# A change to a kernel

A Trainium2 kernel in raw Bass. Each change is traced through the code before it is run; then its result is given, and at the end why.

## The inputs

From the reference program:

~~~python
D_MODEL = 1024
BATCH = 1
SEQ = 512
DEPTH = 2
NSA_HEADS = 8
NSA_GROUPS = 2
NSA_HPG = NSA_HEADS // NSA_GROUPS
NSA_DK = 64
NSA_DV = 64
CMP_BLOCK = 32
CMP_STRIDE = 16
SLC_BLOCK = 64
N_SELECT = 16
WINDOW = 512
MLA_HEADS = 8
MLA_NOPE = 64
MLA_ROPE = 32
MLA_V = 64
MLA_Q_RANK = 384
MLA_KV_RANK = 256
ROPE_THETA = 10000.0
D_FF = 2816
N_MOD = 9
Q_BLOCK = 128
NORM_EPS = 1e-6
IN_SPLITS = (
    NSA_HEADS * NSA_DK,
    NSA_GROUPS * NSA_DK,
    NSA_GROUPS * NSA_DV,
    NSA_GROUPS * NSA_DK,
    NSA_GROUPS * NSA_DV,
    NSA_GROUPS * NSA_DK,
    NSA_GROUPS * NSA_DV,
    3 * NSA_HEADS,
    MLA_Q_RANK,
    MLA_KV_RANK,
    MLA_ROPE,
    2 * D_MODEL,
)
IN_TOTAL = sum(IN_SPLITS)
DEPTH_2 = 1
N_BRANCH = 4
BRANCH_WIDTH = 512
ML_HEADS = 4
ML_DK = 128
ML_DV = 128
FX_HEADS = 4
FX_DH = 128
LRU_WIDTH = 512
LRU_BLOCKS = 8
LRU_BLOCK = 64
CONV_WIDTH = 4
LRU_C = 8.0
GLA_HEADS = 4
GLA_DK = 64
GLA_DV = 128
GLA_RANK = 16
GLA_TAU = 16.0
D_FF_2 = 4 * D_MODEL
CHUNK = 64
def setup_inputs(seed=0):
    out = dict(first_inputs(seed))
    for name, value in second_inputs(seed + 1).items():
        if name != "x":
            out[name + "_2"] = value
    return out
def setup_inputs(seed=0):
    import zlib
    import numpy as np
    out = dict(_drawn_inputs(seed))
    spreads = {}
    factors = {'mla_q_norm': 8.0, 'mla_kv_norm': 3.878, 'fx_qnorm_g_2': 2.933, 'fx_knorm_g_2': 2.751}
    for name, (base, spread) in spreads.items():
        noise = np.random.default_rng([zlib.crc32(name.encode()), seed]).standard_normal(out[name].shape)
        drawn = base * np.exp(spread * noise) if base else spread * noise
        out[name] = __import__('jax').numpy.asarray(drawn.astype(out[name].dtype))
    for name, factor in factors.items():
        out[name] = (out[name] * factor).astype(out[name].dtype)
    return out
~~~

## The kernel

This version passes the check below. Parts that the changes do not touch are left out, as marked.

~~~python
S = 512
DM = 1024
FF1 = 22
FF2 = 32
NRAW = 5
NW = 3
AHEAD = 2
CHUNK_FF = 11
def chunks(n, step):
    return [(a, min(step, n - a)) for a in range(0, n, step)]
def plan():
    t, side = [], []
# ... lines 13 to 17 left out
    def pair(n0, c0, n1, c1):
        t.append((n0, 0, 8, c0 * 128, 128, True))
        t.append((n1, 0, 8, c1 * 128, 128, True))
    def ffn(g, u, d, nf, ahead=False):
        for a, n in chunks(nf, CHUNK_FF):
            for j in range(a, a + n):
                if ahead and j < 4:
# ... lines 25 to 33 stand in the diff
                        fm(u, 8, j)
            for m in range(8):
                for k0, nk in chunks(n, 8):
# ... lines 37 to 84 left out
        for m in range(8):
            fm("zg", 8, 8 * n + m)
    def merge(n):
# ... lines 88 to 94 stand in the diff
    merge(0)
    for c in range(8):
        fm("zfx", 8, c)
# ... lines 98 to 115 left out
def columns():
    at, n = {}, 0
# ... lines 118 to 123 left out
        at[name] = (n, w)
        n += w
    return at, n
class Signal:
    def __init__(self, sem):
        self.sem, self.n, self.at, self.counted = sem, 0, {}, False
    def up(self, *keys, frees=None):
        self.n += 1
        for k in keys + ((("free", frees),) if frees else ()):
            if self.counted:
                assert self.at[k] >= self.n, k
            else:
                self.at[k] = self.n
        return self.sem, 1
    def mark(self, key):
        assert not self.counted or self.at[key] == self.n, key
        self.at[key] = self.n
    def now(self):
        return self.sem, self.n
    def __getitem__(self, key):
        return self.sem, self.at[key] if self.counted else 0
# ... lines 145 to 147 left out
    def wait_ge(self, sem, n):
        if self.seen.get(sem.name, 0) < n:
            self.seen[sem.name] = n
            if self.eng is not None:
                self.eng.wait_ge(sem, n)
# ... lines 153 to 161 left out
    def get(self, name, k0, c0):
        t = self.todo[self.i]
        assert (t[0], t[1], t[3]) == (name, k0, c0), (t, name, k0, c0)
        self.i += 1
        return self.i - 1
class Clock:
    def __init__(self, n):
        self.n, self.m, self.k, self.done = n, 0, 0, []
    def step(self):
        at = (self.m, self.k)
# ... lines 172 to 186 left out
def program(nc, A, OUT):
# ... lines 188 to 191 left out
    MUL, ADD, SUB, MAX, MIN = ALU.mult, ALU.add, ALU.subtract, ALU.max, ALU.min
    todo = plan()
    cols, ncol = columns()
    slot, before, split = {}, {}, [i for i, t in enumerate(todo) if t[5]]
# ... lines 196 to 201 left out
    def sb(ctx, name, shape, dt=F32):
        return ctx.enter_context(nc.sbuf_tensor(f"s_{name}", shape, dt))
    ps = [top.enter_context(nc.psum_tensor(f"ps{i}", [128, 512], F32)) for i in range(8)]
    cst = sb(top, "cst", [128, ncol])
    x = sb(top, "x", [128, 8, 512])
    raw = [sb(top, f"raw{i}", [128, 1024]) for i in range(NRAW)]
    wh = [sb(top, f"wh{i}", [128, 1024], F32R) for i in range(NW)]
    wl = [sb(top, f"wl{i}", [128, 1024], F32R) for i in range(NW)]
    uh = sb(top, "uh", [128, 8, 512], F32R)
    ul = sb(top, "ul", [128, 8, 512], F32R)
    acc = sb(top, "acc", [128, 512])
    tmp = [sb(top, f"tmp{i}", [128, 512]) for i in range(4)]
    mod = sb(top, "mod", [128, 144])
    small = sb(top, "small", [128, 96])
    with ExitStack() as c:
# ... lines 217 to 219 left out
        more = sb(c, "more", [128, 512])
# ... lines 221 to 246 left out
    with ExitStack() as c:
        merged = sb(c, "merged", [128, 8, 512])
        bh, bl = sb(c, "bh", [128, 4, 512], F32R), sb(c, "bl", [128, 4, 512], F32R)
        sg = sb(c, "sg", [128, 8, 512])
        bgh = sb(c, "bgh", [128, 32])
# ... lines 252 to 257 stand in the diff
            lcol = sb(d, "lcol", [128, 4, 4])
            lv = sb(d, "lv", [128, 4, 512])
            lE = [sb(d, f"lE{i}", [128, 512]) for i in range(4)]
        with ExitStack() as d:
# ... lines 262 to 285 left out
    def col(name, i=0, n=1):
        a, w = cols[name]
        assert i + n <= w
        return cst[:, a + i:a + i + n]
# ... lines 290 to 310 left out
    def sem(name):
        return top.enter_context(nc.semaphore(name))
# ... lines 313 to 317 left out
    s_pe, s_act, s_dve, s_pool = (Signal(sem(n)) for n in ("pe_done", "act_done", "dve_done", "pool_done"))
# ... lines 319 to 325 left out
    bank_of = {}
    def bank(g):
        return ps[bank_of[g]]
# ... lines 329 to 334 left out
    def tensor_engine(pe, TE):
        tiles = Tiles(todo)
        ring = [list(range(8)), 0]
        in_bank, gate_now = {}, {}
        def take(g, b=None):
            if b is None:
                b = ring[0][ring[1] % len(ring[0])]
                ring[1] += 1
            last = in_bank.get(b)
            in_bank[b] = g
            bank_of[g] = b
            if last is not None:
                for s in (s_act, s_dve):
                    if ("free", last) in s.at:
                        pe.wait_ge(*s["free", last])
            return ps[b]
        def get(name, k0, c0):
            i = tiles.get(name, k0, c0)
            if todo[i][5]:
                pe.wait_ge(*s_lo["lo", i])
            else:
                pe.wait_ge(*landed(i))
            return i
# ... lines 358 to 361 left out
        def three(o, i, k, h, l, first, last):
            TE.matmul(o, w_hi(i, k), h, start=first, stop=False)
            TE.matmul(o, w_lo(i, k), h, start=False, stop=False)
            return TE.matmul(o, w_hi(i, k), l, start=False, stop=last)
        def fm(g, name, nk, c, h, l, key, k0=0, r0=0):
            o = take(g)
            for a, n in chunks(nk, 8):
                i = get(name, k0 + a, c * 128)
                for j in range(n):
                    k = a + j
                    pe.wait_ge(*s_dve[(*key, r0 + k)])
# ... lines 373 to 375 left out
        def fm_pair(g0, n0, c0, g1, n1, c1, key):
            i0, i1 = get(n0, 0, c0 * 128), get(n1, 0, c1 * 128)
            o0, o1 = take(g0), take(g1)
            for k in range(8):
                pe.wait_ge(*s_dve[(*key, k)])
                a = three(o0[:, :], i0, k, uh[:, k, :], ul[:, k, :], k == 0, k == 7)
# ... lines 382 to 387 stand in the diff
                i = get(name, k0, 0)
                for b in range(4):
                    o = os[b][:, 0:w]
                    for j in range(n):
                        k = k0 + j
                        pe.wait_ge(*s_dve[(*key, k)])
# ... lines 394 to 399 left out
        def sums(o, at, ap):
            for b in range(4):
                ins = TE.matmul(o[:, at + b:at + b + 1], ap[:, sl(b)], ones[:, 0:1], start=True, stop=True)
            return ins
        def row(g, dg):
            o = take(g)
            for b in range(4):
# ... lines 407 to 412 stand in the diff
                pe.wait_ge(*wait)
                sums(o, 0, ap).then_inc(*s_pe.up(("ps", ("ms", st, j))))
            row(("r", st), dg)
        def ffn(st, first=False):
            _, g, u, d, nf = stages[st]
            tiles.side = list(ADA.get(st, []))
            if first:
                four = [(x_, st, j) for j in range(4) for x_ in "gu"]
                os = []
                for k in range(8):
# ... lines 423 to 426 left out
                    for n, f in enumerate(four):
                        c = 4 * (n % 2) + n // 2
                        if k == 0:
                            os.append(take(f))
                        h, lo = wh[slot[i]][:, sl(c)], wl[slot[i]][:, sl(c)]
                        TE.matmul(os[n][:], h, uh[:, k, :], start=k == 0, stop=False)
                        TE.matmul(os[n][:], lo, uh[:, k, :], start=False, stop=False)
                        ins = TE.matmul(os[n][:], h, ul[:, k, :], start=False, stop=k == 7)
                        if n == 7 or k == 7:
                            ins.then_inc(*s_pe.up(*([("w", i)] if n == 7 else []), *([("ps", f)] if k == 7 else [])))
            for a0, n in chunks(nf, CHUNK_FF):
# ... lines 438 to 446 stand in the diff
                for m in range(8):
                    fm(("d", st, a0, m), d, n, m, fh, fl, ("h", st), a0, a0)
# ... lines 449 to 451 left out
        def tail(st):
            return [(acc, s_pool["sq", st]), (tmp[1], s_act["tail", st])]
# ... lines 454 to 462 left out
        def mix(l):
# ... lines 464 to 473 left out
            for j16 in range(2):
                t = [get(f"c1{n}{l}", 0, j16 * 1024) for n in "kv"]
                for jj in range(16):
                    j = 16 * j16 + jj
                    for i in range(2):
                        pe.wait_ge(*s_dve["kv", st, i])
                        src = kv[i][j16].rearrange("p (n s) -> p n s", s=16)[:, j16:j16 + 31, jj]
                        for g in range(2):
                            gs = slice(64 * g, 64 * g + 64)
                            ins = TE.matmul(o[g][32 * i:32 * i + 31, 0:64], src[gs], raw[t[i] % NRAW][gs, 64 * jj:64 * jj + 64], start=j == 0, stop=j == 31)
                            if jj == 15 and i == 1:
                                ins.then_inc(*s_pe.up(*([("raw", t[0]), ("raw", t[1])] if g else []), *([("ps", ("c1", st, g))] if j16 else [])))
# ... lines 486 to 496 left out
            TE.matmul(o[:, 128:256], mq[:, 7, 160:288], raw[i % NRAW][:, 128:256], start=True, stop=True).then_inc(*s_pe.up(("raw", i), ("ps", ("c2", st))))
# ... lines 498 to 541 left out
            for t in range(len(pairs) + 3):
# ... lines 543 to 568 left out
                if 0 <= t - 3 < len(pairs):
# ... lines 570 to 578 left out
                    for j in range(i + 1):
                        for g in range(2):
                            pe.wait_ge(*s_act["pt", (st, n + g)])
                            at = 128 * br + 64 * g if kind == "nsa" else 128 * h + 64 * g
                            v = (vt if kind == "nsa" else mv)[:, j, at:at + 64]
                            ins = TE.matmul(o[g], v, mT[(n + g) % 4][:, sl(j)], start=kind == "mla" and j == 0, stop=j == i and (kind == "mla" or br == 1))
                            if j == i:
                                last = g == 1 and i == 3 and (kind == "mla" or br == 1)
                                ins.then_inc(*s_pe.up(("pv", (st, n + g)), *([("ps", both)] if last else [])))
# ... lines 588 to 590 left out
            ring[1] = 4
            for m in range(8):
                for x_, h_, l_ in (("A", oAh, oAl), ("B", oBh, oBl)):
                    fm(("w" + x_, st, m), f"w{x_.lower()}{l}", 4, m, h_, l_, ("o" + x_, st))
# ... lines 595 to 600 stand in the diff
            if k == 0:
                gate_now["at"] = (take(g, b), get("zg", 0, 128 * (8 * c.n + m)))
            o, i = gate_now["at"]
            three(o[:, :], i, 2 * k, uh[:, 2 * k, :], ul[:, 2 * k, :], k == 0, False)
            ins = three(o[:, :], i, 2 * k + 1, uh[:, 2 * k + 1, :], ul[:, 2 * k + 1, :], False, k == 3)
# ... lines 606 to 613 left out
        def head_norm(br, sq, c):
# ... lines 615 to 621 left out
            for h in range(4):
                row(("hr", br, h), tmp[h])
            fill(c, -c.k % 4)
            fill(c, 4)
        def merge(n, c):
            while c.m < 8:
                fill(c, 1)
            s_pe.mark(("before merge", n))
            for m in range(8):
# ... lines 631 to 640 stand in the diff
            o = take(("acol",))
            pe.wait_ge(*s_dve["ai"])
            for j in range(4):
                ins = TE.transpose(o[:, 4 * j:4 * j + 4], lai[:, sl(j)], ident[0:4, 0:4])
            ins.then_inc(*s_pe.up(("ps", ("acol",))))
            for h in range(4):
                sel = col("sel", 128 * h, 128)[0:4, :]
                mb, eb = take(("mb", h)), take(("eb", h))
# ... lines 649 to 652 left out
                for j in range(4):
                    n = 512 - 128 * j
                    o = take(("mS", h, j))
                    pe.wait_ge(*s_act["lqk", 7])
                    TE.matmul(o[:, 0:n], lqk[:, 4 + h, sl(j)], lqk[:, h, 128 * j:512], start=True, stop=True).then_inc(*s_pe.up(("ps", ("mS", h, j))))
# ... lines 658 to 788 left out
        for k in range(4):
            pe.wait_ge(*s_dve["sq0 pair", k])
            ins = sums(o, 4 * k, uf(2 * k + 1))
        ins.then_inc(*s_pe.up(("ps", ("ms", "f10", 0))))
        row(("r", "f10"), tmp[3])
        for l in range(2):
            if l:
                norm("f11", tail("f11"), tmp[2])
            ffn(f"f1{l}", l == 0)
            norm(f"m{l}", tail(f"m{l}"), tmp[2])
# ... lines 799 to 819 stand in the diff
        rounded = [0]
        def get(name, k0, c0, ahead=AHEAD):
            i = tiles.get(name, k0, c0)
            while rounded[0] <= min(i + ahead, len(todo) - 1):
                t = rounded[0]
                rounded[0] += 1
                if todo[t][5]:
                    n = todo[t][2] * todo[t][4]
                    act.wait_ge(*landed(t))
                    if before[t] is not None:
                        act.wait_ge(*s_pe["w", before[t]])
                    SC.activation(wh[slot[t]][:, 0:n], raw[t % NRAW][:, 0:n], ACT.Copy).then_inc(*s_hi.up(("hi", t)))
            return i
# ... lines 833 to 843 left out
        def fm_pair(n0, c0, n1, c1):
            get(n0, 0, c0 * 128)
            get(n1, 0, c1 * 128, 1)
# ... lines 847 to 852 stand in the diff
        def apply(st, n, dst, shift=None, before_k=None):
            for k in range(n):
                if before_k:
                    before_k(k)
                act.wait_ge(*s_dve["ap", st, k])
                if shift is None:
                    SC.activation(dst[:, k, :], tmp[k % 4][:], ACT.Copy).then_inc(*s_act.up(("uh", st, k)))
                else:
                    SC.activation(dst[:, k, :], tmp[k % 4][:], ACT.Identity, bias=shift(k), scale=1.0).then_inc(*s_act.up(("uh", st, k)))
        def square(st, m, dst):
# ... lines 863 to 868 stand in the diff
        def ffn(st, after, first=False):
            _, g, u, d, nf = stages[st]
            tiles.side = list(ADA.get(st, []))
# ... lines 872 to 881 stand in the diff
                        act.wait_ge(*s_dve["h", st, jj - 4])
                    SC.activation(s[:], bank(("g", st, jj))[:], ACT.Silu if u else ACT.Relu).then_inc(*s_act.up(("gate", st, jj), frees=("g", st, jj)))
                    if u and jj and not (first and jj < 4):
                        fm(u, 8, jj, 0, st)
                    act.wait_ge(*s_dve["prod", st, jj])
                    if a0:
                        act.wait_ge(*s_pe["ps", ("d", st, a0 - CHUNK_FF, 7)])
                    SC.activation(fh[:, j, :], s[:], ACT.Copy).then_inc(*s_act.up(("hh", st, jj)))
                for m in range(8):
                    fm(d, n, m, a0, st)
                    if a0 + n == nf and st == "f21":
                        act.wait_ge(*s_dve["x", after, m])
                        if m == 0:
                            SC.activation(more[:], x[:, 0, :], ACT.Square, scale=col("fin")).then_inc(*s_act.up(("fin", 0)))
                        elif m < 7:
# ... lines 897 to 907 stand in the diff
            act.wait_ge(*s_pe["end", st])
            act.wait_ge(*s_dve["end", st])
            act.wait_ge(*s_pool["end", st])
        def exps(st, n, u, P, F):
# ... lines 912 to 914 left out
            SC.activation(p[:, 0:L], p[:, 0:L], ACT.Exp, bias=few(F, n, 0), scale=-1.0, accum_out=few(F, n, 1)).then_inc(*s_act.up(("e", (st, n))))
# ... lines 916 to 921 left out
        def mix(l):
# ... lines 923 to 950 left out
            SC.activation(v31(pc), v31(pc), ACT.Exp, scale=-1.0).then_inc(*s_act.up(("pc", st)))
# ... lines 952 to 954 left out
            for b in range(4):
                act.wait_ge(*s_pe["ps", (("inT", st), b)])
                SC.activation(vt[:, b, :], bank((("inT", st), b))[:, 0:256], ACT.Copy).then_inc(*s_act.up(("vt", st)))
                SC.activation(gt[:, b, :], bank((("inT", st), b))[:, 256:280], ACT.Tanh, scale=0.5).then_inc(*s_act.up(("gt", st), frees=(("inT", st), b)))
# ... lines 959 to 1026 left out
        def feature(g, name, i, dst, bias, key, func=ACT.Identity, scale=1.0):
# ... lines 1028 to 1030 left out
        def log_sigmoid(t, src, wait, key):
# ... lines 1032 to 1036 left out
            SC.activation(t, t, ACT.Ln, bias=1.0).then_inc(*s_act.up((key, "ln")))
        def settle(c):
            for m in c.settled():
# ... lines 1040 to 1044 left out
                SC.activation(sg[:, m, :], bank(g)[:], ACT.Tanh, bias=bgh[:, i:i + 1], scale=0.5).then_inc(*s_act.up(g, frees=g))
# ... lines 1046 to 1069 left out
        def merge(n, c):
# ... lines 1071 to 1076 left out
            for m in range(8):
                fm(f"br{n}", 4, m)
                if n == 3:
                    act.wait_ge(*s_dve["merged", 3, m])
                    SC.activation(uh[:, m, :], merged[:, m, :], ACT.Copy).then_inc(*s_act.up(("muh", m)))
# ... lines 1082 to 1084 left out
            act.wait_ge(*s_dve["end", sec])
            act.wait_ge(*s_pool["end", sec])
        def final(k):
            act.wait_ge(*s_dve["u", "s", 7])
# ... lines 1089 to 1097 stand in the diff
                for k in {2: (0, 1), 3: (2, 3), 4: (4, 5), 5: (6, 7)}.get(i, ()):
                    final(k)
            fm("zml", 8, 8)
            act.wait_ge(*s_pe["ps", ("ml", 8)])
            SC.activation(rows[:], bank(("ml", 8))[:], ACT.Identity, bias=col("bml", 8)).then_inc(*s_act.up("rows"))
            bi = cst[64:68, cols["bml"][0] + 8:cols["bml"][0] + 9]
            SC.activation(lai[:], bank(("ml", 8))[64:68, :], ACT.Identity, bias=bi).then_inc(*s_act.up("lai", frees=("ml", 8)))
            log_sigmoid(tmp[0][:], rows[:], s_act["rows"], "ls")
            for i in range(4):
                fm("zml", 8, 9 + i)
                act.wait_ge(*s_dve["lmo raw", i])
                SC.activation(lmo[:, i, :], lmo[:, i, :], ACT.Tanh, scale=0.5).then_inc(*s_act.up(("lmo", i)))
            tokens("zmlT")
            c = Clock(0)
            for h in range(4):
                d0, d1 = tmp[2 * (h % 2)], tmp[2 * (h % 2) + 1]
                act.wait_ge(*s_pe["ps", ("eb", h)])
                if h > 1:
                    act.wait_ge(*s_dve["hv", h - 2])
                SC.activation(d0[:], bank(("eb", h))[:], ACT.Exp, scale=-1.0).then_inc(*s_act.up(("me", h), frees=("eb", h)))
                for j in range(4):
# ... lines 1119 to 1123 left out
                    SC.activation(lE[j][:, 0:n], bank(("mb", h))[:, 128 * j:512], ACT.Exp, bias=lcol[:, j, h:h + 1], scale=-1.0).then_inc(
# ... lines 1125 to 1129 left out
            barrier("ml")
# ... lines 1131 to 1164 left out
            SC.activation(rbd[:], raw[i % NRAW][:], ACT.Copy).then_inc(*s_act.up("rbd", ("raw", i)))
# ... lines 1166 to 1177 left out
            for i in range(4):
# ... lines 1179 to 1181 left out
                SC.activation(rR[:, i, :], bank(("ga", i))[:], ACT.Tanh, bias=rhb[:, i:i + 1], scale=0.5).then_inc(*s_act.up(("rR", i), frees=("ga", i)))
                act.wait_ge(*s_pe["ps", ("gx", i)])
                SC.activation(rI[:, i, :], bank(("gx", i))[:], ACT.Tanh, bias=rhb[:, 4 + i:5 + i], scale=0.5).then_inc(*s_act.up(("rI", i), frees=("gx", i)))
                fill(c)
                act.wait_ge(*s_dve["rlog", i])
                SC.activation(rT[:, i, :], rR[:, i, :], ACT.Tanh, scale=-1.0).then_inc(*s_act.up(("rT", i)))
# ... lines 1188 to 1200 left out
            for j in range(2):
                act.wait_ge(*s_pe["ps", ("la", j)])
                SC.activation(ggg[:, 1 + j, :], bank(("la", j))[:], ACT.Identity, bias=col("gba", j)).then_inc(*s_act.up(("la", j), frees=("la", j)))
# ... lines 1204 to 1206 left out
            for i in range(2):
# ... lines 1208 to 1210 left out
                act.wait_ge(*s_dve["kd raw", i])
# ... lines 1212 to 1214 left out
                SC.activation(gE[:, i, :], bc, ACT.Exp, scale=-1.0).then_inc(*s_act.up(("gEn", i)))
            for i in range(4):
                feature(("gl", 4 + i), "zgla", 4 + i, tmp[i][:], col("bgla", 4 + i), ("gs", i))
                act.wait_ge(*s_act.now())
                SC.activation(ggg[:, i, :], tmp[i][:], ACT.Tanh, scale=0.5).then_inc(*s_act.up(("gg", i)))
            tokens("zglaT")
            c = Clock(3)
            for i in range(2):
                act.wait_ge(*s_dve["gk", i])
                copy(("kT", i), gE[:, i, :], bank(("kT", i))[:], ("kdT", i))
            fill(c)
            fill(c, 2)
            for h in range(4):
                fill(c)
                copy(("go", h), ghs[:, h, :], bank(("go", h))[:], ("ghs", h))
            head_norm(3, ghs, c)
            barrier("gl")
# ... lines 1232 to 1238 stand in the diff
        for k in range(0, 8, 2):
            act.wait_ge(*s_x_at(k))
            SC.activation(uf(k), x[:, k, :], ACT.Square).then_inc(*s_act.up(("sq0", k)))
# ... lines 1242 to 1251 left out
        apply("f10", 8, uh, lambda k: mod[:, q0 + k:q0 + k + 1], rest)
        for l in range(2):
            if l:
                norm("f11")
            ffn(f"f1{l}", f"m{l}", l == 0)
            norm(f"m{l}")
            mix(l)
# ... lines 1259 to 1268 stand in the diff
        rest = [0]
        def get(name, k0, c0, ahead=AHEAD):
            i = tiles.get(name, k0, c0)
            while rest[0] <= min(i + ahead, len(todo) - 1):
                t = rest[0]
                rest[0] += 1
                if todo[t][5]:
                    n, w = todo[t][2] * todo[t][4], slot[t]
                    dve.wait_ge(*s_hi["hi", t])
                    V.tensor_tensor(wl[w][:, 0:n], raw[t % NRAW][:, 0:n], wh[w][:, 0:n].bitcast(F32), SUB).then_inc(*s_lo.up(("lo", t)))
            return i
        def ada(st, l, g, k, ahead=AHEAD):
# ... lines 1281 to 1285 left out
            V.tensor_tensor_reduce(raw[i % NRAW][:], raw[i % NRAW][:], crow[:], 1.0, 0.0, MUL, ADD, mod[:, o:o + 1]).then_inc(*s_dve.up(("raw", i)))
            dve.wait_ge(*s_dve.now())
            dve.wait_ge(*CONST)
            V.tensor_scalar(mod[:, o:o + 1], mod[:, o:o + 1], col(f"bada{l}", 8 * g + k), v, ADD, op).then_inc(*s_dve.up(("mod", l, g, k)))
# ... lines 1290 to 1297 left out
        def fm_pair(n0, c0, n1, c1):
            get(n0, 0, c0 * 128)
            get(n1, 0, c1 * 128, 1)
# ... lines 1301 to 1306 stand in the diff
        def diag(g, dg, at):
            for b in range(4):
                V.tensor_scalar(dg[:, sl(b)], ident, small[:, at + b:at + b + 1], None, MUL).then_inc(*s_dve.up(("diag", g, b)))
        def mean(g, at, n, div, eps, key):
            dve.wait_ge(*s_pe["ps", g])
            V.tensor_scalar(small[:, at:at + n], bank(g)[:, at:at + n], 1.0 / div, eps, MUL, ADD).then_inc(*s_dve.up(key, frees=g))
        def more_mean(g, at, div, key):
            dve.wait_ge(*s_pe["ps", g])
            dve.wait_ge(*s_dve.now())
            V.scalar_tensor_tensor(small[:, at:at + 4], bank(g)[:, 0:4], 1.0 / div, small[:, at:at + 4], MUL, ADD).then_inc(*s_dve.up(key, frees=g))
        def norm(st, parts, dg):
            mean(("ms", st, 0), 0, 4, DM, 1e-6, ("mean", st))
            for j in range(1, parts):
# ... lines 1320 to 1326 stand in the diff
                else:
                    dve.wait_ge(*s_act["uh", st, k])
                    V.scalar_tensor_tensor(dst_l[:, k, :], tmp[k % 4][:], shift(k), dst_h[:, k, :].bitcast(F32), ADD, SUB).then_inc(*s_dve.up((*key, k)))
            for k in range(n + 1):
                if k < n:
                    if before_k:
                        before_k(k)
                    dve.wait_ge(*s_pe["ps", g])
# ... lines 1335 to 1341 stand in the diff
                elif after_k:
                    continue
                if k > 0 and not after_k:
                    rest_of(k - 1)
        def modulated(st, *more_args):
            q = MOD[st]
            apply(st, ("u", st), x, 8, ("r", st), uh, ul, lambda k: mod[:, q + 8 + k:q + 9 + k], lambda k: mod[:, q + k:q + k + 1], *more_args)
        def update(g, m, gate, key):
            dve.wait_ge(*s_pe["ps", g])
            if gate is None:
                V.tensor_tensor(x[:, m, :], bank(g)[:], x[:, m, :], ADD).then_inc(*s_dve.up(key, frees=g))
            else:
                V.scalar_tensor_tensor(x[:, m, :], bank(g)[:], gate, x[:, m, :], MUL, ADD).then_inc(*s_dve.up(key, frees=g))
        def ffn(st, after, first=False):
            _, g, u, d, nf = stages[st]
            tiles.side = list(ADA.get(st, []))
# ... lines 1358 to 1367 stand in the diff
                            fm(u, 8, jj, 0, st)
                        dve.wait_ge(*s_pe["ps", ("u", st, jj)])
                        dve.wait_ge(*s_act["gate", st, jj])
# ... lines 1371 to 1382 stand in the diff
            dve.wait_ge(*s_pe["end", st])
            dve.wait_ge(*s_act["end", st])
            dve.wait_ge(*s_pool["end", st])
        def soft(st, n, bias, P, F):
            L = bias.shape[-1]
# ... lines 1388 to 1390 left out
            V.tensor_tensor_reduce(P[n % 4][:, 0:L], bank(("S", (st, n)))[:, 0:L], bias, 1.0, 3.0e38, ADD, MIN, few(F, n, 0)).then_inc(
# ... lines 1392 to 1404 left out
        def mix(l):
# ... lines 1406 to 1506 left out
            for t in range(len(pairs) + 1):
# ... lines 1508 to 1510 left out
                if t < len(pairs):
                    kind, h, i, br = pairs[t]
                    L = 128 * i + 128
                    for g in range(2):
                        n = 2 * t + g
                        if kind == "nsa":
                            dve.wait_ge(*s_pool["slope", st, h, g])
                            bias = slope[2 * (h % 2) + g][:, 384 - 128 * i:512]
                        else:
                            dve.wait_ge(*table(f"mask {st}"))
                            bias = mmask[:, 384 - 128 * i:512]
# ... lines 1522 to 1589 left out
        def head_norm(br, hs, gain, gate, c):
# ... lines 1591 to 1599 left out
            for h in range(5):
                if h < 4:
# ... lines 1602 to 1605 left out
                    V.scalar_tensor_tensor(hs[:, h, :], hs[:, h, :], col(gain, h), gate[:, h, :], MUL, MUL).then_inc(*s_dve.up(("hn", br, h)))
# ... lines 1607 to 1633 left out
        def log_sigmoid(t, src, key):
            dve.wait_ge(*s_act[key, "ln"])
            V.scalar_tensor_tensor(t, src, 0.0, t, MIN, SUB).then_inc(*s_dve.up((key, "log")))
            dve.wait_ge(*s_dve.now())
# ... lines 1638 to 1645 stand in the diff
            for i in range(4):
                fm("zml", 8, 9 + i)
                g = ("ml", 9 + i)
                dve.wait_ge(*s_pe["ps", g])
                V.tensor_scalar(lmo[:, i, :], bank(g)[:], col("bml", 9 + i), None, ADD).then_inc(*s_dve.up(("lmo raw", i), frees=g))
# ... lines 1651 to 1656 left out
            V.tensor_tensor(lai[:], lai[:], ffx[0:4, :], SUB).then_inc(*s_dve.up("ai"))
# ... lines 1658 to 1663 left out
            for h in range(4):
# ... lines 1665 to 1678 left out
                V.tensor_tensor(lqk[:, h, :], bank(("nb", h))[:], d1[:], MUL).then_inc(*s_dve.up(("hv", h), frees=("nb", h)))
            head_norm(0, lqk, "mlg", lmo, c)
            barrier("ml")
            merge(0, c)
            V.tensor_scalar(xgs[:], col("fq"), -(128.0 ** -0.5), None, MUL).then_inc(*s_dve.up("xgs"))
# ... lines 1684 to 1742 left out
            for i in range(4):
                fm("zlru", 8, i)
                src = rR[:, i % 2, :]
# ... lines 1746 to 1801 left out
            for i in range(2):
                bc, kd = ghs[:, i, :], ghs[:, 2 + i, :]
                dve.wait_ge(*s_dve["bc", i])
                V.tensor_tensor(b64(kd), b64(bc)[:, :, 63:64].broadcast_to([128, 8, 64]), b64(bc), SUB).then_inc(*s_dve.up(("kd raw", i)))
# ... lines 1806 to 1839 left out
            barrier("gl")
            merge(3, c)
            for m in range(8):
# ... lines 1843 to 1848 stand in the diff
            V.tensor_tensor(uf(k), x[:, k, :], x[:, k, :], MUL).then_inc(*s_dve.up(("sq0", k)))
            dve.wait_ge(*s_dve.now())
            dve.wait_ge(*s_act["sq0", k - 1])
            V.tensor_tensor(uf(k), uf(k), uf(k - 1), ADD).then_inc(*s_dve.up(("sq0 pair", k // 2)))
        ada("f10", 0, 1, 0, 0)
        dve.wait_ge(*s_pe["ps", ("ms", "f10", 0)])
        V.reduce_sum(small[:, 0:4], bank(("ms", "f10", 0))[:, 0:16].rearrange("p (k b) -> p b k", b=4), AX.X).then_inc(
            *s_dve.up(("sum", "f10"), frees=("ms", "f10", 0)))
        dve.wait_ge(*s_dve.now())
        V.tensor_scalar(small[:, 0:4], small[:, 0:4], 1.0 / DM, 1e-6, MUL, ADD).then_inc(*s_dve.up(("mean", "f10")))
# ... lines 1859 to 1866 left out
        for l in range(2):
            if l:
                norm("f11", 2, tmp[2])
            modulated(f"f1{l}", None if l else later, None if l else split)
            ffn(f"f1{l}", f"m{l}", l == 0)
            norm(f"m{l}", 2, tmp[2])
            modulated(f"m{l}")
# ... lines 1874 to 1879 stand in the diff
        more_mean(("fs", 1), 0, DM, ("mean", "s"))
        more_mean(("fs", 2), 4, DM, ("mean", "fin", 2))
        dve.wait_ge(*s_pool["rstd", "s"])
        V.tensor_tensor(small[:, 4:8], small[:, 4:8], small[:, 32:36], MUL).then_inc(*s_dve.up(("fin", 0)))
        dve.wait_ge(*s_dve.now())
# ... lines 1885 to 1901 stand in the diff
            pool.wait_ge(*wait)
            half = col("half", 0, 4)
            for j in range(n // 4):
                a = at + 4 * j
                PO.tensor_tensor(small[:, 32 + a:36 + a], small[:, a:a + 4], half, ALU.pow).then_inc(*s_pool.up(("rstd", key)))
        def squares(st, fin=False):
            for m in range(7):
                pool.wait_ge(*s_dve["x", st, m])
                if m == 0:
                    PO.tensor_tensor(acc[:], x[:, 0, :], x[:, 0, :], MUL).then_inc(*s_pool.up(("sq", st, 0)))
# ... lines 1912 to 1915 left out
                PO.tensor_tensor(acc[:], acc[:], t[:], ADD).then_inc(*s_pool.up(("sq", st, m), ("sq", st)))
                if fin:
                    pool.wait_ge(*s_act["fin", m])
                    PO.tensor_tensor(more[:], more[:], tmp[2 + m % 2][:], ADD).then_inc(*s_pool.up(("fin", m), "sq fin"))
# ... lines 1920 to 1924 left out
        def mix(l):
# ... lines 1926 to 1932 left out
            for i in range(3):
                pool.wait_ge(*s_act["dn", st, i])
                if i == 0:
                    PO.tensor_tensor(acc[:], cq[:, 0, :], cq[:, 0, :], MUL).then_inc(*s_pool.up(("cq", st, 0)))
# ... lines 1937 to 1940 left out
                PO.tensor_tensor(acc[:], acc[:], t[:], ADD).then_inc(*s_pool.up(("cq", st, i)))
# ... lines 1942 to 2005 left out
    def sync_engine(sp, SY):
        at = [0, 0]
# ... lines 2008 to 2010 left out
        def upto(name, more=7):
            while at[0] < min(starts[name] + more if name else len(todo), len(todo)):
                i = at[0]
                name_, k0, nk, c0, w, parts = todo[i]
                n, off, last = nk * w, at[1], i - NRAW
# ... lines 2016 to 2112 left out
def arrange(x):
# ... lines 2114 to 2149 left out
    at, pieces, bias = 0, {}, {}
# ... lines 2151 to 2224 left out
~~~

## The check

Each version is built for the chip and then run in the instruction-level simulator with its race detector on. The run must end, and the outputs must be finite and agree with the reference within bounds. A version can fail by a data race, a semaphore race, a deadlock, NaN or inf, wrong values, a read of memory that it has not written, or a refusal by the build. The simulator fills memory that was never written with NaN and refuses most reads of bytes that still belong to an earlier tile. The race detector takes semaphore waits and drains, with what follows from them, as order. Queue order serves between TensorE's matmuls and transposes, except in the row-tile case below; on another engine it does not order a compute instruction's write after an earlier compute instruction's read, whatever the distance. It also counts as data races, when nothing orders them, two engines on one PSUM bank and 32-partition quadrant, reads included; two matmuls from different row tiles of one tiling mode into one bank and quadrant; and two Pool instructions in which different Q7 cores both read or both write the same 16 partitions, the cores being counted from each operand's start partition. A wait on an engine's compute instruction covers its earlier compute instructions. Most reads of SBUF or PSUM bytes last written under another tensor's name are refused, padding included.

## Change 1, to the kernel above

~~~diff
--- before.py
+++ after.py
@@ -25,9 +25,9 @@
                     continue
                 if j == 0 and u:
                     pair(g, 0, u, 0)
-                elif j < 2 and not u:
-                    if j == 0:
-                        pair(g, 0, g, 1)
+                elif j < 4 and not u:
+                    if j % 2 == 0:
+                        pair(g, j, g, j + 1)
                 else:
                     fm(g, 8, j)
                     if u:
@@ -88,7 +88,8 @@
         for m in range(8):
             fm(f"br{n}", 4, m)
     pair("zml", 0, "zml", 1)
-    for c in range(2, 13):
+    pair("zml", 2, "zml", 3)
+    for c in range(4, 13):
         fm("zml", 8, c)
     tokens("zmlT")
     gates(0)
@@ -252,6 +253,8 @@
         ffx = sb(c, "ffx", [128, 512])
         rows = sb(c, "rows", [128, 512])
         with ExitStack() as d:
+            gxh, gxl = sb(d, "gxh", [128, 8, 512], F32R), sb(d, "gxl", [128, 8, 512], F32R)
+        with ExitStack() as d:
             lqk = sb(d, "lqk", [128, 8, 512])
             lmo = sb(d, "lmo", [128, 4, 512])
             lai, lmx, lfm = (sb(d, n, [4, 512]) for n in ("lai", "lmx", "lfm"))
@@ -382,6 +385,16 @@
                 b = three(o1[:, :], i1, k, uh[:, k, :], ul[:, k, :], k == 0, k == 7)
             a.then_inc(*s_pe.up(("w", i0), ("ps", g0)))
             b.then_inc(*s_pe.up(("w", i1), ("ps", g1)))
+        def raw_pair(st, g0, g1, name, between):
+            i0, i1 = get(name, 0, 0), get(name, 0, 128)
+            o0, o1 = take(g0), take(g1)
+            for k in range(8):
+                between.get(k, lambda: None)()
+                pe.wait_ge(*s_dve["gx", st, k])
+                a = three(o0[:, :], i0, k, gxh[:, k, :], gxl[:, k, :], k == 0, k == 7)
+                b = three(o1[:, :], i1, k, gxh[:, k, :], gxl[:, k, :], k == 0, k == 7)
+            a.then_inc(*s_pe.up(("w", i0), ("ps", g0)))
+            b.then_inc(*s_pe.up(("w", i1), ("ps", g1)))
         def tm(g, name, nk, w, per, h, l, key):
             os = [take((g, b)) for b in range(4)]
             for k0, n in chunks(nk, per):
@@ -407,6 +420,11 @@
                 pe.wait_ge(*s_dve["diag", g, b])
                 ins = TE.matmul(o[:, sl(b)], ones, dg[:, sl(b)], start=True, stop=True)
             ins.then_inc(*s_pe.up(("ps", g)))
+        def norm_sums(st, parts):
+            for j, (ap, wait) in enumerate(parts):
+                o = take(("ms", st, j))
+                pe.wait_ge(*wait)
+                sums(o, 0, ap).then_inc(*s_pe.up(("ps", ("ms", st, j))))
         def norm(st, parts, dg):
             for j, (ap, wait) in enumerate(parts):
                 o = take(("ms", st, j))
@@ -438,9 +456,13 @@
                 for jj in range(a0, a0 + n):
                     if first and jj < 4:
                         continue
-                    if jj == 0:
-                        fm_pair(("g", st, 0), g, 0, ("u", st, 0) if u else ("g", st, 1), u or g, 0 if u else 1, ("u", st))
-                    elif u or jj > 1:
+                    if jj == 0 and not u:
+                        raw_pair(st, ("g", st, 0), ("g", st, 1), g, {2: lambda: norm_sums(st, tail(st)), 4: lambda: row(("r", st), tmp[2])})
+                    elif jj == 0:
+                        fm_pair(("g", st, 0), g, 0, ("u", st, 0), u, 0, ("u", st))
+                    elif jj == 2 and not u:
+                        fm_pair(("g", st, 2), g, 2, ("g", st, 3), g, 3, ("u", st))
+                    elif u or jj > 3:
                         fm(("g", st, jj), g, 8, jj, uh, ul, ("u", st))
                         if u:
                             fm(("u", st, jj), u, 8, jj, uh, ul, ("u", st))
@@ -595,6 +617,21 @@
             for m in range(8):
                 fm(("wo", st, m), f"wo{l}", 8, m, yh, yl, ("y", st))
             s_pe.mark(("end", st))
+        def final_sums():
+            o = take(("fs", 0))
+            pe.wait_ge(*s_pool["sq", "s"])
+            sums(o, 0, acc)
+            pe.wait_ge(*s_pool["sq fin"])
+            sums(o, 4, more).then_inc(*s_pe.up(("ps", ("fs", 0))))
+            o = take(("fs", 1))
+            pe.wait_ge(*s_act["tail", "s"])
+            sums(o, 0, tmp[1]).then_inc(*s_pe.up(("ps", ("fs", 1))))
+            o = take(("fs", 2))
+            pe.wait_ge(*s_act["tail fin"])
+            sums(o, 0, tmp[3]).then_inc(*s_pe.up(("ps", ("fs", 2))))
+        def final_rows():
+            row(("r1",), tmp[2])
+            row(("r", "s"), tmp[0])
         def gate(c, b):
             m, k = c.step()
             g = ("zg", c.n, m)
@@ -631,10 +668,11 @@
                 fm(("br", n, m), f"br{n}", 4, m, bh, bl, ("y", n))
         def second():
             u = ("u", "s")
-            ring[:] = [list(range(6)), 0]
+            raw_pair("s", ("ml", 0), ("ml", 1), "zml", {2: final_sums, 6: final_rows})
+            ring[:] = [list(range(6)), (bank_of["r", "s"] + 1) % 8 % 6]
             pe.wait_ge(*SEL)
-            fm_pair(("ml", 0), "zml", 0, ("ml", 1), "zml", 1, u)
-            for i in range(2, 13):
+            fm_pair(("ml", 2), "zml", 2, ("ml", 3), "zml", 3, u)
+            for i in range(4, 13):
                 fm(("ml", i), "zml", 8, i, uh, ul, u)
             tokens("zmlT", u)
             c = Clock(0)
@@ -799,21 +837,7 @@
             mix(l)
             norm(f"f2{l}", tail(f"f2{l}"), tmp[2])
             ffn(f"f2{l}")
-        o = take(("fs", 0))
-        pe.wait_ge(*s_pool["sq", "s"])
-        sums(o, 0, acc)
-        pe.wait_ge(*s_pool["sq fin"])
-        sums(o, 4, more).then_inc(*s_pe.up(("ps", ("fs", 0))))
-        o = take(("fs", 1))
-        pe.wait_ge(*s_act["tail", "s"])
-        sums(o, 0, tmp[1]).then_inc(*s_pe.up(("ps", ("fs", 1))))
-        o = take(("fs", 2))
-        pe.wait_ge(*s_act["tail fin"])
-        sums(o, 0, tmp[3]).then_inc(*s_pe.up(("ps", ("fs", 2))))
-        row(("r1",), tmp[2])
-        row(("r", "s"), tmp[0])
         second()
-        norm("up", tail("up"), tmp[2])
         ffn("up")
     def scalar_engine(act, SC):
         tiles = Tiles(todo)
@@ -847,6 +871,12 @@
         def tm(name, nk, per):
             for k0, n in chunks(nk, per):
                 get(name, k0, 0)
+        def two_pairs(name):
+            def at(k):
+                if k == 4:
+                    fm_pair(name, 0, name, 1)
+                    fm_pair(name, 2, name, 3)
+            return at
         def copy(g, dst, src, key, scale=1.0):
             act.wait_ge(*s_pe["ps", g])
             SC.activation(dst, src, ACT.Copy, scale=scale).then_inc(*s_act.up(key, frees=g))
@@ -863,6 +893,8 @@
             act.wait_ge(*s_dve["x", st, m])
             act.wait_ge(*s_pool["sq", st, 5])
             SC.activation(dst[:], x[:, m, :], ACT.Square).then_inc(*s_act.up(("tail", st)))
+        def gained(st, m, gain):
+            SC.activation(gxh[:, m, :], x[:, m, :], ACT.Identity, bias=0.0, scale=gain(m)).then_inc(*s_act.up(("gx", st, m)))
         def norm(st):
             q = MOD[st]
             apply(st, 8, uh, lambda k: mod[:, q + k:q + k + 1])
@@ -872,10 +904,10 @@
             for a0, n in chunks(nf, CHUNK_FF):
                 for j in range(n):
                     jj = a0 + j
-                    s = tmp[jj % 4]
-                    if jj == 0 and not first:
-                        fm_pair(g, 0, u or g, 0 if u else 1)
-                    elif (u or jj > 1) and not (first and jj < 4):
+                    s = tmp[jj % 4] if u or jj > 1 else (acc, more)[jj]
+                    if jj == 0 and u and not first:
+                        fm_pair(g, 0, u, 0)
+                    elif (u or jj > 3) and not (first and jj < 4):
                         fm(g, 8, jj, 0, st)
                     act.wait_ge(*s_pe["ps", ("g", st, jj)])
                     if jj > 3:
@@ -897,11 +929,15 @@
                             if m > 2:
                                 act.wait_ge(*s_pool["fin", m - 2])
                             SC.activation(tmp[2 + m % 2][:], x[:, m, :], ACT.Square, scale=col("fin", m)).then_inc(*s_act.up(("fin", m)))
+                        if m < 7:
+                            act.wait_ge(*s_dve["fn"])
+                            gained("s", m, lambda k: small[:, 64 + k:65 + k])
             if after:
                 square(after, 7, tmp[1])
             if st == "f21":
                 act.wait_ge(*s_pool["fin", 5])
                 SC.activation(tmp[3][:], x[:, 7, :], ACT.Square, scale=col("fin", 7)).then_inc(*s_act.up("tail fin"))
+                gained("s", 7, lambda k: small[:, 64 + k:65 + k])
             while tiles.side:
                 side(st)
             s_act.mark(("end", st))
@@ -1089,9 +1125,13 @@
             SC.activation(x[:, k, :], x[:, k, :], ACT.Identity, bias=0.0, scale=col("fin", k)).then_inc(*s_act.up(("fx", k)))
         def second():
             act.wait_ge(*s_dve["bgh"])
-            fm_pair("zml", 0, "zml", 1)
-            for i in range(8):
-                if i > 1:
+            for i in range(2):
+                copy(("ml", i), lqk[:, i, :], bank(("ml", i))[:], ("ml raw", i))
+            for i in range(2):
+                act.wait_ge(*s_dve["ml", i])
+                SC.activation(lqk[:, i, :], lqk[:, i, :], ACT.Identity, bias=col("bml", i)).then_inc(*s_act.up(("lqk", i)))
+            for i in range(2, 8):
+                if i > 3:
                     fm("zml", 8, i)
                 act.wait_ge(*s_pe["ps", ("ml", i)])
                 SC.activation(lqk[:, i, :], bank(("ml", i))[:], ACT.Identity, bias=col("bml", i)).then_inc(*s_act.up(("lqk", i), frees=("ml", i)))
@@ -1232,7 +1272,11 @@
             merge(3, c)
             for m in range(8):
                 fm("wo2", 8, m)
+                if m < 7:
+                    act.wait_ge(*s_dve["x", "up", m])
+                    gained("up", m, lambda k: col("n2", k))
             square("up", 7, tmp[1])
+            gained("up", 7, lambda k: col("n2", k))
             barrier("s")
         act.wait_ge(*table("crow f10"))
         SC.activation(crow[:], crow[:], ACT.Silu).then_inc(*s_act.up(("crow", "f10")))
@@ -1259,10 +1303,10 @@
             norm(f"f2{l}")
             ffn(f"f2{l}", "f11" if l == 0 else "s")
         act.wait_ge(*s_dve["fn"])
-        apply("s", 8, uh)
+        apply("s", 8, uh, None, two_pairs("zml"))
         copy(("r1",), acc[:], bank(("r1",))[:], "rowcopy")
         second()
-        apply("up", 8, uh)
+        apply("up", 8, uh, None, two_pairs("up2"))
         ffn("up", None)
     def vector_engine(dve, V):
         tiles = Tiles(todo)
@@ -1301,6 +1345,12 @@
         def tm(name, nk, per):
             for k0, n in chunks(nk, per):
                 get(name, k0, 0)
+        def two_pairs(name):
+            def at(k):
+                if k == 4:
+                    fm_pair(name, 0, name, 1)
+                    fm_pair(name, 2, name, 3)
+            return at
         def low(dst, src, hi, wait, key):
             dve.wait_ge(*wait)
             V.tensor_tensor(dst, src, hi.bitcast(F32), SUB).then_inc(*s_dve.up(key))
@@ -1320,7 +1370,10 @@
                 more_mean(("ms", st, j), 0, DM, ("mean", st))
             dve.wait_ge(*s_pool["rstd", st])
             diag(("r", st), dg, 32)
-        def apply(st, key, src, n, g, dst_h, dst_l, scale, shift=None, before_k=None, after_k=None):
+        def gained(st, m, gain):
+            dve.wait_ge(*s_act["gx", st, m])
+            V.scalar_tensor_tensor(gxl[:, m, :], x[:, m, :], gain(m), gxh[:, m, :].bitcast(F32), MUL, SUB).then_inc(*s_dve.up(("gx", st, m)))
+        def apply(st, key, src, n, g, dst_h, dst_l, scale, shift=None, before_k=None, after_k=None, last=True):
             def rest_of(k):
                 if shift is None:
                     low(dst_l[:, k, :], tmp[k % 4][:], dst_h[:, k, :], s_act["uh", st, k], (*key, k))
@@ -1335,7 +1388,7 @@
                     if after_k and k:
                         dve.wait_ge(*s_act["row", st])
                     V.scalar_tensor_tensor(tmp[k % 4][:], src[:, k, :], scale(k), more[:] if after_k and k else bank(g)[:], MUL, MUL).then_inc(
-                        *s_dve.up(("ap", st, k), frees=g if k == (0 if after_k else n - 1) else None))
+                        *s_dve.up(("ap", st, k), frees=g if last and k == (0 if after_k else n - 1) else None))
                     if after_k:
                         after_k(k)
                         rest_of(k)
@@ -1358,10 +1411,10 @@
             for a0, n in chunks(nf, CHUNK_FF):
                 for j in range(n):
                     jj = a0 + j
-                    s = tmp[jj % 4]
-                    if jj == 0 and not first:
-                        fm_pair(g, 0, u or g, 0 if u else 1)
-                    elif (u or jj > 1) and not (first and jj < 4):
+                    s = tmp[jj % 4] if u or jj > 1 else (acc, more)[jj]
+                    if jj == 0 and u and not first:
+                        fm_pair(g, 0, u, 0)
+                    elif (u or jj > 3) and not (first and jj < 4):
                         fm(g, 8, jj, 0, st)
                     if u:
                         if jj and not (first and jj < 4):
@@ -1371,12 +1424,19 @@
                         V.tensor_tensor(s[:], s[:], bank(("u", st, jj))[:], MUL).then_inc(*s_dve.up(("prod", st, jj), frees=("u", st, jj)))
                     else:
                         dve.wait_ge(*s_act["gate", st, jj])
+                        if jj < 2:
+                            V.tensor_tensor(s[:], s[:], bank(("r", st))[:], MUL).then_inc(*s_dve.up(("normed", st, jj), frees=("r", st) if jj else None))
+                            dve.wait_ge(*s_dve["normed", st, jj])
                         V.tensor_tensor(s[:], s[:], s[:], MUL).then_inc(*s_dve.up(("prod", st, jj)))
                     low(fl[:, j, :], s[:], fh[:, j, :], s_act["hh", st, jj], ("h", st, jj))
                 for m in range(8):
                     fm(d, n, m, a0, st)
                     gate = mod[:, MOD[st] + 16 + m:MOD[st] + 17 + m] if st in MOD else None
                     update(("d", st, a0, m), m, gate, ("x", after if a0 + n == nf else (st, a0), m))
+                    if st == "f21" and a0 + n == nf:
+                        for k in (m - 1,) if m < 7 else (6, 7):
+                            if k >= 0:
+                                gained("s", k, lambda k: small[:, 64 + k:65 + k])
             while tiles.side:
                 side(st)
             s_dve.mark(("end", st))
@@ -1638,8 +1698,7 @@
         def second():
             u = ("u", "s")
             V.tensor_scalar(bgh[:], col("bg", 0, 32), 0.5, None, MUL).then_inc(*s_dve.up("bgh"))
-            fm_pair("zml", 0, "zml", 1)
-            for i in range(2, 9):
+            for i in range(4, 9):
                 fm("zml", 8, i)
             log_sigmoid(tmp[0][:], rows[:], "ls")
             V.tensor_tensor_scan(ffx[:], tmp[0][:], tmp[0][:], 0.0, ADD, ALU.bypass).then_inc(*s_dve.up("ffx"))
@@ -1843,6 +1902,9 @@
                 fm("wo2", 8, m)
                 dve.wait_ge(*s_pool["fx", m])
                 update(("wo", "s", m), m, None, ("x", "up", m))
+                for k in (m - 1,) if m < 7 else (6, 7):
+                    if k >= 0:
+                        gained("up", k, lambda k: col("n2", k))
             barrier("s")
         for k in range(1, 8, 2):
             dve.wait_ge(*s_x_at(k))
@@ -1874,6 +1936,9 @@
             mix(l)
             norm(f"f2{l}", 2, tmp[2])
             modulated(f"f2{l}")
+            if l:
+                V.tensor_tensor(small[:, 64:72], col("fin", 0, 8), col("n1", 0, 8), MUL).then_inc(*s_dve.up("fn"))
+                dve.wait_ge(*s_dve["fn"])
             ffn(f"f2{l}", "f11" if l == 0 else "s")
         mean(("fs", 0), 0, 4, DM, 1e-6, ("mean", "fin", 0))
         V.tensor_scalar(small[:, 4:8], bank(("fs", 0))[:, 4:8], 1.0 / DM, 0.0, MUL, ADD).then_inc(*s_dve.up(("mean", "fin", 1), frees=("fs", 0)))
@@ -1885,17 +1950,19 @@
         V.tensor_tensor(small[:, 4:8], small[:, 4:8], small[:, 32:36], MUL).then_inc(*s_dve.up(("fin", 1)))
         dve.wait_ge(*s_dve.now())
         V.tensor_scalar(small[:, 4:8], small[:, 4:8], 1e-6, None, ADD).then_inc(*s_dve.up(("fin", 2)))
-        V.tensor_tensor(small[:, 64:72], col("fin", 0, 8), col("n1", 0, 8), MUL).then_inc(*s_dve.up("fn"))
         diag(("r1",), tmp[2], 32)
         dve.wait_ge(*s_pool["rstd", "fin"])
         V.tensor_tensor(small[:, 36:40], small[:, 36:40], small[:, 32:36], MUL).then_inc(*s_dve.up(("fin", 3)))
         dve.wait_ge(*s_dve.now())
         diag(("r", "s"), tmp[0], 36)
         dve.wait_ge(*s_dve["fn"])
-        apply("s", ("u", "s"), x, 8, ("r", "s"), uh, ul, lambda k: small[:, 64 + k:65 + k])
+        apply("s", ("u", "s"), x, 8, ("r", "s"), uh, ul, lambda k: small[:, 64 + k:65 + k], None, two_pairs("zml"), last=False)
+        for i in range(2):
+            dve.wait_ge(*s_act["ml raw", i])
+            V.tensor_tensor(lqk[:, i, :], lqk[:, i, :], bank(("r", "s"))[:], MUL).then_inc(*s_dve.up(("ml", i), frees=("r", "s") if i else None))
         second()
         norm("up", 2, tmp[2])
-        apply("up", ("u", "up"), x, 8, ("r", "up"), uh, ul, lambda k: col("n2", k))
+        apply("up", ("u", "up"), x, 8, ("r", "up"), uh, ul, lambda k: col("n2", k), None, two_pairs("up2"), last=False)
         ffn("up", None)
     def pool_engine(pool, PO):
         def rstd(key, wait, at, n):
~~~

### Trace

1. The hunks in order.
 - `plan`: squared-ReLU stages (`not u`) now take their first four gate tiles as two pairs. `zml` takes pairs 0/1 and 2/3, then 4 to 12.
 - Allocation: `gxh`, `gxl` are new, `[128, 8, 512]` F32R each, in a scope of their own that shares bytes with the following scope (`lqk`, `lmo`, `lai`, ...).
 - PE: new `raw_pair` (two banks, waits on `s_dve["gx", st, k]`), `norm_sums`, `final_sums`, `final_rows`. `ffn` calls `raw_pair` for `up`. `second` begins with `raw_pair`, then sets the ring from `bank_of["r", "s"]`. The old inline final sums and `norm("up", ...)` are removed.
 - ACT: new `two_pairs` and `gained` (writes `gxh`). `ffn` uses `(acc, more)[jj]` for the first two gates of `up`. `gained("s", m)` is in f21 and `gained("up", m)` in the `wo2` loop. `second` copies `ml` 0/1 raw, then adds the bias.
 - DVE: `two_pairs`, `gained` (writes `gxl`), `last=False`, a product with `bank(("r", st))` for `up`, an earlier `fn`, and an `ml` 0/1 product with `bank(("r", "s"))` placed before `second()`.

2. Tile order. `plan` emits zml0, zml1, zml2, zml3, zml4. PE gets 0 and 1 in `raw_pair`, 2 and 3 in `fm_pair`, then `range(4, 13)`. ACT and DVE get 0 to 3 in `two_pairs("zml")` at k = 4, then `i > 3` and `range(4, 9)`. The sequences agree. For `up`, the tiles are g0 to g3, then single tiles from `jj > 3`, and all three engines match.

3. Can PE start `raw_pair("s")` before ACT or DVE calls `get` on zml0? Let L be the last f21 tile. Its `get` has ahead 2, so ACT rounds and DVE splits L+1 = zml0 and L+2 = zml1. The slot of zml1 was last used by L-1, which PE finishes on its own. PE's waits on `s_lo["lo", i]` for both tiles are met, provided that no side tiles stand at the end of f21 (that part of the plan is left out).

4. The `gx` data for stage s. `small[:, 64:72]` is written before f21 with `up("fn")`, and ACT waits for it before `gained`. ACT first waits on `s_dve["x", after, m]`, so x is final. At m = 0 DVE issues no gx, at m = 3 it issues gx 2, and at m = 7 it issues gx 6 and 7. ACT issues gx 7 after `square(after, 7, tmp[1])`. That square needs x 7 and pool's `sq` 5, which do not depend on DVE's gx 7. DVE's wait on ACT gx 7 therefore ends.
 `gxh` and `gxl` are 16 KiB each per partition. Whether `fh`/`fl` lie clear of them is in left-out lines, and nothing is concluded from that.

5. PE in `raw_pair("s")`. At k = 2 `final_sums` waits for pool and ACT squares, all issued in f21. DVE then does the means and the diagonals. At k = 6 `final_rows` waits for `diag`, which DVE issues before `apply("s")`. Takes: ml0, ml1, fs0, fs1, fs2, r1, r s, which is seven banks of a ring of eight, so none repeats inside the block. It ends with `a.then_inc` and `b.then_inc`, giving ("ps", ml0) and ("ps", ml1).

6. `apply("s")` with `two_pairs`. At k = 4 DVE calls `before_k(4)` before ap 4. It needs hi of zml2, zml3 and zml4. ACT reaches its own `before_k(4)` after ap 3, which DVE issued in its trip k = 3. ACT's rounding of zml3 and zml4 needs PE's `w` of zml0 and zml1, given at the end of `raw_pair`. PE needs only rows already diagonalised. Both engines pass, and trips 5 to 7 run as usual. DVE's last trip k = 8 does `rest_of(7)`, which needs ACT's `uh` 7. All of these finish.

7. What follows on DVE? In program order:
 `for i in range(2): dve.wait_ge(*s_act["ml raw", i])`, then the `V.tensor_tensor(lqk...)` with `up(("ml", i), ...)`, then `second()`.
 Inside `second()` the first instruction is `V.tensor_scalar(bgh[:], col("bg", 0, 32), 0.5, None, MUL).then_inc(*s_dve.up("bgh"))`.
 With D as the DVE count after `apply("s")`, ml 0 is D+1, ml 1 is D+2, and bgh is D+3.

8. What follows on ACT? After `apply("s", 8, uh, None, two_pairs("zml"))` comes `copy(("r1",), acc[:], ..., "rowcopy")`, whose row exists by step 5. Then `second()` begins with the unchanged line
 `act.wait_ge(*s_dve["bgh"])`,
 and only afterwards runs `copy(("ml", i), lqk[:, i, :], bank(("ml", i))[:], ("ml raw", i))`.
 Does some other instruction let this wait pass? In the counted pass `Signal.__getitem__` gives the number of `up("bgh")`. `up` in the counted pass asserts `self.at[k] >= self.n`, so the recorded number cannot be below the D+3 of this instruction. `seen` cannot hold D+3 either: ACT's previous DVE waits were on ap values, at most D. The wait is therefore emitted and needs at least D+3.

9. The cycle by hand. ACT stands at DVE count >= D+3. DVE stands at `s_act["ml raw", 0]` with its count at D. "ml raw 0" is incremented by the ACT copy behind the bgh wait. No other engine increments `s_dve`, and the bgh instruction is behind DVE's own wait. Before the change DVE entered `second()` directly after `apply`, and no wait on an ACT result from `second` stood ahead of bgh. The new `ml` product introduces that wait.
 Can the engines run past the waits? Each wait stands in its own engine's stream. The Trainium skill's PSUM page gives the ScalarE and VectorE queues as strict FIFO, so later instructions do not overtake. The stop does not depend on timing.

10. Bytes shared by `lqk` and `gxh`. ACT would write `lqk[:, 0, :]` after a's last matmul, which reads index 7 of `gxh`/`gxl`. The remaining b matmul also reads only index 7, while `lqk[:, 0, :]` covers `gxh[:, 0, :]`. This would be clean, and the later writes follow PE progress.

11. Stage `up`. `relu(z) * r` is squared, equal to `relu(z * r)` squared for positive r, and `frees=("r", st) if jj` releases the row after its last reader. `acc` is rewritten by the gate after its sums, since the ("ps", g) completion at k = 7 follows the sums at k = 2 on PE. `more` is written by ACT before DVE reads it. Nothing is found here, and it is not reached anyway.

12. Weighing. The f21 code and `raw_pair` before the stop show no fault in the printed lines; the placement of `fh`/`fl` stays unseen. The mutual wait of step 9 is certain on every schedule: ACT needs `bgh` before the raw copies, and DVE needs the raw copies before `bgh`. The forecast is a deadlock at the entry of the second block.

Verdict before the run: it deadlocks (chance of passing: 3 in 100).

### Result

The version deadlocked.

~~~text
DeadlockException: Deadlock detected!
simulate(): machine quiescent with 41 timeline(s) still parked — deadlock:
  core 0 I-1290: parked on SemWait { wait: SyncWait { sync_type: semaphore, id: 109, ant_name: Some("weights_lo"), wait_mode: sem_ge_imm, wait_value: Some(450), wait_reg: None }, receive_overhead_ns: 0 }
  core 0 I-13877: parked on SemWait { wait: SyncWait { sync_type: semaphore, id: 111, ant_name: Some("act_done"), wait_mode: sem_ge_imm, wait_value: Some(823), wait_reg: None }, receive_overhead_ns: 12 }
  core 0 I-22724: parked on SemWait { wait: SyncWait { sync_type: semaphore, id: 111, ant_name: Some("act_done"), wait_mode: sem_ge_imm, wait_value: Some(823), wait_reg: None }, receive_overhead_ns: 7 }
[cut]
~~~

## Trying a fix

Steps 7 to 9 found it. Value 823 of `act_done` is likely ("ml raw", 0), awaited by DVE and, as the free of ("ml", 0), by PE. `weights_lo` 450 is likely a raw-slot wait behind stalled DVE. ACT's line is cut. Its `bgh` wait must follow the raw copies.

~~~diff
--- before.py
+++ after.py
@@ -1125,5 +1125,4 @@
             SC.activation(x[:, k, :], x[:, k, :], ACT.Identity, bias=0.0, scale=col("fin", k)).then_inc(*s_act.up(("fx", k)))
         def second():
-            act.wait_ge(*s_dve["bgh"])
             for i in range(2):
                 copy(("ml", i), lqk[:, i, :], bank(("ml", i))[:], ("ml raw", i))
@@ -1131,4 +1130,5 @@
                 act.wait_ge(*s_dve["ml", i])
                 SC.activation(lqk[:, i, :], lqk[:, i, :], ACT.Identity, bias=col("bml", i)).then_inc(*s_act.up(("lqk", i)))
+            act.wait_ge(*s_dve["bgh"])
             for i in range(2, 8):
                 if i > 3:
~~~

The raw copies now need only the PE results of `raw_pair`, so DVE can do both products and reach `bgh`. ACT still waits for `bgh` before any gate uses it. No count or byte changes. The remaining risk is a fault hidden behind the stop: the bytes shared by `gxh`, `gxl` and left-out tensors, or the bank order after the ring shrinks to six. Neither shows a fault in the printed lines. Chance of passing: 80 in 100.

The patched version passed the check.

The run confirms the moved wait. The passing check does not settle which engines stood on 823 and 450: those readings lean on left-out lines. It was not run on a chip. The patch cures the fault and gives up nothing of the change. The `bgh` wait still precedes the copies of ml 2 to 7, which do not use it, as it did before; it could stand later. The wait did not have to follow the raw copies, as the try says it must: with the wait left in place, setting VectorE's `bgh` instruction ahead of its two `ml` products would break the cycle too.

## Why change 1 failed

The rule comes from the code: each engine executes its waits in its own stream, so two engines stop for good when each one's increment sits behind the other's wait. Before the change the `bgh` wait could open ScalarE's `second()`, because VectorE waited for nothing from that block ahead of `bgh`. A chip would hang too, since the semaphore waits are the program's own; not run.

The trace in hindsight. The forecast was right. Steps 7 to 9 decided it, and they hold. The deadlock, and the pass once that one wait was moved, bear the cycle out, though ScalarE's own parked line is cut from the message. Step 3's absence of side tiles at the end of f21 and step 4's place of `fh`/`fl` rested on left-out lines; the patched version keeps both arrangements, and it passes the simulator, which says nothing of the chip. Step 10's reuse of the `gxh` bytes by `lqk` is likewise kept in the patched version.

To carry over. When a change puts a wait on another engine's result ahead of an existing block, list what the instructions behind the new wait signal, and check that the other engine does not need one of those signals, directly or through a third engine, before it produces that result.
